# A change to a kernel

A Trainium2 kernel in Tile. Each change is traced through the code before it is run; then its result is given, and at the end why.

## The inputs

From the reference program:

~~~python
D_MODEL = 1024
BATCH = 1
SEQ = 1024
DEPTH = 1
DEC_BATCH = 8
DEC_SEQ = 4
PAST_LEN = 4096
PAGE_SIZE = 128
ATTN_WIDTH = D_MODEL // 2
HEAD_DIM = 64
N_HEADS = ATTN_WIDTH // HEAD_DIM
N_KV_HEADS = 2
GROUP = N_HEADS // N_KV_HEADS
KV_WIDTH = N_KV_HEADS * HEAD_DIM
WINDOW = 128
POOL_WIDTH = D_MODEL - ATTN_WIDTH
POOL_WINDOWS = (2, 4, 8, 16)
N_POOL_GROUPS = len(POOL_WINDOWS)
POOL_GROUP_WIDTH = POOL_WIDTH // N_POOL_GROUPS
POOL_STATE = max(POOL_WINDOWS) - 1
IN_WIDTH = ATTN_WIDTH + 2 * KV_WIDTH + POOL_WIDTH
MIX_WIDTH = ATTN_WIDTH + POOL_WIDTH
D_FF = ((8 * D_MODEL + 3 * 256 - 1) // (3 * 256)) * 256
PLE_DIM = 256
EPS = 1e-6
kernel_name = "hymba_pool_swa_sink_decoder_step"
_drawn_inputs = setup_inputs
def setup_inputs(seed: int = 0) -> dict:
    key = jax.random.key(seed)
    ks = jax.random.split(key, 24)
    f32 = jnp.float32
    def nrm(k, shape, scale):
        return jax.random.normal(k, shape, f32) * scale
    def gain(k, shape):
        return 1.0 + 0.1 * jax.random.normal(k, shape, f32)
    return {
        "x_prompt": nrm(ks[0], (BATCH, SEQ, D_MODEL), 1.0),
        "x_sample": nrm(ks[1], (DEC_BATCH, DEC_SEQ, D_MODEL), 1.0),
        "p_prompt": nrm(ks[2], (DEPTH, BATCH, SEQ, PLE_DIM), 1.0),
        "p_sample": nrm(ks[3], (DEPTH, DEC_BATCH, DEC_SEQ, PLE_DIM), 1.0),
        "cache_k": nrm(ks[4], (DEPTH, DEC_BATCH, WINDOW, N_KV_HEADS, HEAD_DIM), 1.0),
        "cache_v": nrm(ks[5], (DEPTH, DEC_BATCH, WINDOW, N_KV_HEADS, HEAD_DIM), 1.0),
        "state_pool": nrm(ks[6], (DEPTH, DEC_BATCH, POOL_STATE, POOL_WIDTH), 1.0),
        "norm_mix_pre": gain(ks[7], (DEPTH, D_MODEL)),
        "norm_mix_post": gain(ks[8], (DEPTH, D_MODEL)),
        "norm_ffn_pre": gain(ks[9], (DEPTH, D_MODEL)),
        "norm_ffn_post": gain(ks[10], (DEPTH, D_MODEL)),
        "w_in": nrm(ks[11], (DEPTH, D_MODEL, IN_WIDTH), D_MODEL ** -0.5),
        "w_out": nrm(ks[12], (DEPTH, MIX_WIDTH, D_MODEL), MIX_WIDTH ** -0.5),
        "attn_sinks": nrm(ks[13], (DEPTH, N_HEADS), 0.5),
        "w_pool": nrm(ks[14], (DEPTH, N_POOL_GROUPS, POOL_GROUP_WIDTH, POOL_GROUP_WIDTH), POOL_GROUP_WIDTH ** -0.5),
        "pool_scale": gain(ks[15], (DEPTH, POOL_WIDTH)),
        "w_gate": nrm(ks[16], (DEPTH, D_MODEL, D_FF), D_MODEL ** -0.5),
        "w_up": nrm(ks[17], (DEPTH, D_MODEL, D_FF), D_MODEL ** -0.5),
        "w_down": nrm(ks[18], (DEPTH, D_FF, D_MODEL), D_FF ** -0.5),
        "w_ple": nrm(ks[19], (DEPTH, PLE_DIM, D_MODEL), PLE_DIM ** -0.5),
        "w_ple_gate": nrm(ks[20], (DEPTH, D_MODEL, D_MODEL), D_MODEL ** -0.5),
    }
def setup_inputs(seed=0):
    import zlib
    import numpy as np
    out = dict(_drawn_inputs(seed))
    spreads = {}
    factors = {'attn_sinks': 8.0}
    for name, (base, spread) in spreads.items():
        noise = np.random.default_rng([zlib.crc32(name.encode()), seed]).standard_normal(out[name].shape)
        drawn = base * np.exp(spread * noise) if base else spread * noise
        out[name] = __import__('jax').numpy.asarray(drawn.astype(out[name].dtype))
    for name, factor in factors.items():
        out[name] = (out[name] * factor).astype(out[name].dtype)
    return out
~~~

## The kernel

This version passes the check below. Parts that the changes do not touch are left out, as marked.

~~~python
from contextlib import ExitStack
import numpy as np
import concourse.bass as bass
import concourse.tile as tile
from concourse import mybir
from concourse._compat import with_exitstack
from concourse.masks import make_identity
F32 = mybir.dt.float32
F32R = mybir.dt.float32r
AF = mybir.ActivationFunctionType
ALU = mybir.AluOpType
AX = mybir.AxisListType
P = 128
D = 1024
KC = D // P
SEQ = 1024
NDEC, DSEQ = 8, 4
T = SEQ + NDEC * DSEQ
G = 3
N = T // G
NS = (N,) * G
OFF = tuple(N * g for g in range(G + 1))
NX = N
TB = 3
WIN = 128
NB = SEQ // WIN
PW = (2, 4, 8, 16)
PST = 15
FFC = 22
SLAB = 2
NSLAB = FFC // SLAB
AHEAD = 5
LOOK = 4
PLE = 256
EPS = 1e-6
NEG = -1.0e30
UPRE = 16
UEXT = PST + DSEQ
ULEN = UPRE + SEQ + NDEC * UEXT
W_PAIRS = 4
W_RAW = 3
WARM = 8
A_SLOTS = 28
# ... lines 44 to 75 left out
):
    nc = tc.nc
    te, ve, se, ge = nc.tensor, nc.vector, nc.scalar, nc.gpsimd
    cpool = ctx.enter_context(tc.tile_pool(name="cpool", bufs=1))
    wpool = ctx.enter_context(tc.tile_pool(name="wpool", bufs=1))
    apool = ctx.enter_context(tc.tile_pool(name="apool", bufs=1))
    spool = ctx.enter_context(tc.tile_pool(name="spool", bufs=2))
    psum = ctx.enter_context(tc.tile_pool(name="psum", bufs=8, space=bass.MemoryType.PSUM))
    dpool = ctx.enter_context(tc.tile_pool(name="dpool", bufs=1, space=bass.MemoryType.DRAM))
    cnt = [0]
    def nm(s):
        cnt[0] += 1
        return f"{s}{cnt[0]}"
    def act_tile(shape, dt=F32, s="a"):
        return apool.tile(shape, dt, tag="a", bufs=A_SLOTS, name=nm(s))
    def half(g, dt=F32, s="h"):
        return act_tile([P, 4, NS[g]], dt, s)
    pinned = [False]
    def mt(out, src):
        ins = te.transpose(out, src, ident)
        if pinned[0]:
            tc.keep_in_program_order(ins)
    def mm(*args, **kw):
        ins = te.matmul(*args, **kw)
        if pinned[0]:
            tc.keep_in_program_order(ins)
    def bank():
        return psum.tile([P, 512], F32, tag="b", name=nm("b"))
    def tmp(n, s="t", dt=F32):
        return spool.tile([P, n], dt, tag="tmp", bufs=6, name=nm(s), padded_shape=[P, NX])
    def const(shape, src=None, s="c", dt=F32):
        t = cpool.tile(shape, dt, name=nm(s))
        if src is not None:
            nc.scalar.dma_start(t, src)
        return t
    gn = const([P, 4, KC], gains)
    psc, skp, skd = const([P, 4]), const([P, 8]), const([P, 2])
    ident = const([P, P])
    make_identity(nc, ident)
    ones = const([P, P])
    ge.memset(ones, 1.0)
    ones_r = const([P, P], dt=F32R)
    ge.tensor_copy(ones_r, ones)
# ... lines 119 to 121 left out
    fixed = [False]
    def fix(ins):
        if fixed[0]:
            tc.keep_in_program_order(ins)
    def split(hi, lo, src):
        fix(se.copy(hi, src))
        fix(ve.tensor_tensor(lo, src, hi.bitcast(F32), op=ALU.subtract))
    raws, pairs = {}, {}
    def w_load(j):
        if j >= len(plan) or j in raws:
            return
        src, shape = plan[j]
        t = wpool.tile(shape, F32, tag="wr", bufs=W_RAW, name=nm("wr"))
        nc.sync.dma_start(t, src)
        raws[j] = t
    def w_tile(shape, s):
        return wpool.tile(shape, F32R, tag="wp", bufs=2 * W_PAIRS, name=nm(s))
    def w_split(j, home=None):
        if j >= len(plan) or j in pairs:
            return
        w_load(j)
        shape = plan[j][1]
        hi, lo = (home(shape, F32R) if home else w_tile(shape, s) for s in ("wh", "wl"))
        split(hi, lo, raws[j])
        pairs[j] = (hi, lo)
    def weights(j, ahead=W_PAIRS - 1):
        for i in range(j, j + ahead + 1):
            w_split(i)
            w_load(i + 1)
        return pairs[j]
    def add_plan(src, shape):
        plan.append((src, shape))
        return len(plan) - 1
    U0 = [add_plan(w_in[6 + c], [P, KC, P]) for c in range(4)]
    WK = add_plan(w_in[0], [P, KC, P])
    WV = add_plan(w_in[1], [P, KC, P])
    WQ = [add_plan(w_in[2 + c], [P, KC, P]) for c in range(4)]
    WOP = [add_plan(w_out_a[1, j], [P, 4, 256]) for j in range(2)]
    WOA, WO = [], []
    for _ in range(2):
        WOA.append([add_plan(w_out_a[0, j], [P, 4, 256]) for j in range(2)])
        WO.append([None] * 4 + [add_plan(w_out_b[m], [P, KC, P]) for m in range(4)])
    WALK = [(s, (2,)) for s in range(AHEAD)]
    WALK += [(s, (0, 1, 2)) for s in range(AHEAD, NSLAB)]
    WALK += [(s, (0, 1)) for s in range(AHEAD)]
    ITEMS = []
    def item(kind, *js):
        ITEMS.append((kind, js))
        return len(ITEMS) - 1
    def direct_item(src, shape):
        return item("direct", add_plan(src, shape))
    WGU, WD = [], []
    for s, gs in WALK:
        pairs_of = []
        for i in range(SLAB):
            c = SLAB * s + i
            jg = direct_item(w_gu[c, 0], [P, KC, P])
            if 0 not in gs:
                ju = direct_item(w_gu[c, 1], [P, KC, P])
            if i == 0 and WD:
                last_s = WALK[len(WD) - 1][0]
                WD[-1] = [direct_item(w_dn[last_s, j], [P, SLAB, 512]) for j in range(2)]
            if 0 in gs:
                ju = direct_item(w_gu[c, 1], [P, KC, P])
            js = item("sums", ITEMS[jg][1][0], ITEMS[ju][1][0]) if 0 in gs else None
            pairs_of.append((jg, ju, js))
        WGU.append(pairs_of)
        WD.append(None)
    WPE = [[], []]
    def plan_ple(n, m):
        wp = direct_item(w_ple[m // 4], [P, 2, 512]) if m % 4 == 0 else WPE[n][-1][0]
        WPE[n].append((wp, direct_item(w_pg[m], [P, KC, P])))
    FIRST = 1
    for m in range(FIRST):
        plan_ple(0, m)
    WD[-1] = [direct_item(w_dn[WALK[-1][0], j], [P, SLAB, 512]) for j in range(2)]
    for m in range(FIRST, KC):
        plan_ple(0, m)
    PAIRS = ((1, 0), (3, 2), (5, 4), (7, 6))
    W1 = {a: WPE[0][a] if a == KC - 1 else None for a, _ in PAIRS}
    wp1 = WPE[0][-1][0]
    wp0 = None
    for a in (5, 3, 1):
        if a == 3:
            wp0 = item("home", add_plan(w_ple[0], [P, 2, 512]))
        W1[a] = (wp0 if a < 4 else wp1), direct_item(w_pg[a], [P, KC, P])
    W2 = {}
    for a, b in PAIRS:
        ja = ITEMS[W1[a][1]][1][0] if a == 1 else add_plan(w_pg[a], [P, KC, P])
        jb = add_plan(w_pg[b], [P, KC, P])
        if a == 5:
            wp0 = item("home", add_plan(w_ple[1], [P, 2, 512]))
        W2[a] = wp0, item("half", jb), item("sums", ja, jb)
    made = {}
    def need(k, ahead=LOOK):
        for i in range(len(made), min(k + ahead + 1, len(ITEMS))):
            kind, js = ITEMS[i]
            if kind in ("direct", "home"):
                w_split(js[0], act_tile if kind == "home" else None)
                made[i] = pairs[js[0]]
            elif kind == "half":
                w_load(js[0])
                t = w_tile([P, KC, P], "w2")
                made[i] = t[:, 0:4, :], t[:, 4:8, :]
                split(*made[i], raws[js[0]][:, 4:8, :])
            else:
                for j in js:
                    w_load(j)
                made[i] = w_sums(*(raws[j] for j in js))
            for kind, js in ITEMS[i + 1 : i + 3]:
                for j in js:
                    w_load(j)
        return made[k]
    def gemm(ps, ops, start=True, stop=True):
        last = len(ops) - 1
        for i, (wh, wl, xh, xl) in enumerate(ops):
            mm(ps, wh, xh, start=start and i == 0, stop=False)
            mm(ps, wh, xl, start=False, stop=False)
            mm(ps, wl, xh, start=False, stop=stop and i == last)
    def ops8(w, xs):
        wh, wl = w
        return [
            (wh[:, k, :], wl[:, k, :], xs[k // 4][0][:, k % 4, :], xs[k // 4][1][:, k % 4, :])
            for k in range(KC)
        ]
    ordered = [True]
    def order(ins):
        if ordered[0]:
            tc.keep_in_program_order(ins)
    def rstd_steps(acc, wait=14, even=False):
        n = acc.shape[1]
        at = (0, P, n - P)
        sm = bank()
        for i, lo in enumerate(at + at[2:] * even):
            mm(sm[:, i : i + 1], acc[:, lo : lo + P], ones[:, 0:1], start=True, stop=True)
        sd = spool.tile([P, TB], F32, tag="sd", name=nm("sd"))
        se.activation(sd, sm[:, :TB], AF.Sqrt, bias=epst, scale=1.0 / D)
        ve.reciprocal(sd, sd)
        hl = spool.tile([P, 2, TB], F32R, tag="hl", name=nm("hl"))
        ve.tensor_copy(hl[:, 0], sd)
        ve.tensor_tensor(hl[:, 1], sd, hl[:, 0].bitcast(F32), op=ALU.subtract)
        dg = spool.tile([P, 2, 3 * P], F32R, tag="dg", name=nm("dg"))[:, :, :n]
        f = hl.bitcast(F32)
        rest = n - 2 * P
        dg1 = lambda: ve.tensor_tensor(
            dg[:, :, : 2 * P].rearrange("p h (i k) -> p h i k", k=P),
            ident.unsqueeze(1).unsqueeze(1).to_broadcast([P, 2, 2, P]),
            f[:, :, 0:2].unsqueeze(3).to_broadcast([P, 2, 2, P]),
            op=ALU.mult,
        )
        dg2 = lambda: ve.tensor_tensor(
            dg[:, :, 2 * P :],
            ident[:, P - rest :].unsqueeze(1).to_broadcast([P, 2, rest]),
            f[:, :, 2:3].to_broadcast([P, 2, rest]),
            op=ALU.mult,
        )
        order(dg1())
        order(dg2())
        yield 6, wait
        ps = bank()
        for h in range(2):
            mm(ps[:, :n], ones_r, dg[:, h], start=h == 0, stop=h == 1)
        return ps[:, :n]
    def acc_tile(g):
        return spool.tile([P, NS[g]], F32, tag=f"acc{g}", bufs=1, name=nm("acc"))
    def sum_halves(sqs, g):
        a, b = sqs
        add = ve.tensor_tensor(a, a, b, op=ALU.add)
        if g == 1:
            order(add)
        ve.tensor_tensor(a[:, 0:2, :], a[:, 0:2, :], a[:, 2:4, :], op=ALU.add)
        acc = acc_tile(g)
        ve.tensor_tensor(acc, a[:, 0, :], a[:, 1, :], op=ALU.add)
        return acc
    def bc4(r):
        return r.unsqueeze(1).to_broadcast([P, 4, r.shape[1]])
    def load(dst, src):
        tc.keep_in_program_order(nc.sync.dma_start(dst, src))
    tc.keep_in_program_order(se.activation(const([P, 1]), epst, AF.Sqrt))
    warm = bank()
    for _ in range(WARM):
        te.matmul(warm[:, :P], ones, ones, start=True, stop=True)
    xr = {}
    def x_load(g, h, n=1):
        xr[g, h] = half(g, s="xr")
        for c in range(0, 4, 4 // n):
            cs = slice(c, c + 4 // n)
            k = slice(4 * h + c, 4 * h + c + 4 // n)
            load(xr[g, h][:, cs, :], x[:, k, OFF[g] : OFF[g + 1]])
    xs, acc1, r1 = [[None] * 2 for _ in range(G)], [None] * G, [None] * G
    def x_operand(g, h, behind=False):
        t = xr[g, h]
        hi, lo = half(g, F32R), half(g, F32R)
        for c in range(4):
            gc = gn[:, 0, 4 * h + c : 4 * h + c + 1]
            fix(se.activation(hi[:, c, :], t[:, c, :], AF.Identity, scale=gc))
            ins = ve.scalar_tensor_tensor(
                lo[:, c, :], t[:, c, :], gc, hi[:, c, :].bitcast(F32), op0=ALU.mult, op1=ALU.subtract
            )
            (order if behind else fix)(ins)
        xs[g][h] = hi, lo
    def x_squares(g):
        sqs = [xr[g, h] for h in range(2)]
        for t in sqs:
            fix(se.activation(t, t, AF.Square))
        acc1[g] = sum_halves(sqs, g)
    def u_load(c, h):
        j = U0[c]
        if h == 0:
            shape = plan[j][1]
            raws[j] = act_tile(shape) if c == 3 else wpool.tile(shape, F32, tag="wr", bufs=W_RAW, name=nm("wr"))
        load(raws[j][:, 4 * h : 4 * h + 4, :], plan[j][0][:, 4 * h : 4 * h + 4, :])
    def u_split(c, h):
        j = U0[c]
        if h == 0:
            pairs[j] = w_tile(plan[j][1], "wh"), w_tile(plan[j][1], "wl")
        split(*(t[:, 4 * h : 4 * h + 4, :] for t in pairs[j]), raws[j][:, 4 * h : 4 * h + 4, :])
# ... lines 339 to 365 left out
    for dst, src in ((psc, pscale), (skp, sink_p), (skd, sink_d)):
        load(dst, src)
    wpl = wpool.tile([P, 4, P], F32, tag="wr", bufs=W_RAW, name="wpl")
    nc.sync.dma_start(wpl, w_pool)
    mixp, mixa = [None] * G, [None] * G
    def mix_tiles(g):
        return half(g, F32R, "mh"), half(g, F32R, "ml")
# ... lines 373 to 381 left out
    def toks(a, g):
        lo, hi = UPRE + OFF[g], UPRE + min(SEQ, OFF[g + 1])
        parts = [(a[:, lo:hi], slice(0, hi - lo))]
        if hi - lo < NS[g]:
            d = a[:, UPRE + SEQ : ULEN].rearrange("p (b t) -> p b t", t=UEXT)
            parts.append((d[:, :, PST:], slice(hi - lo, NS[g])))
        return parts
    def like(a, v):
        return a.rearrange("p (b t) -> p b t", t=DSEQ) if len(v.shape) == 3 else a
# ... lines 391 to 395 left out
    def u_decode(c):
        return us[c][:, UPRE + SEQ : ULEN].rearrange("p (b t) -> p b t", t=UEXT)
    def u_prod(c, g, h):
        if h == 0:
            ups[c, g] = bank()
        ps = ups[c, g][:, : NS[g]]
        wh, wl = pairs[U0[c]]
        xh, xl = xs[g][h]
        for k in range(4):
            mm(ps, wh[:, 4 * h + k, :], xh[:, k, :], start=h == 0 and k == 0, stop=False)
            mm(ps, wh[:, 4 * h + k, :], xl[:, k, :], start=False, stop=False)
        for k in range(4):
            mm(ps, wl[:, 4 * h + k, :], xh[:, k, :], start=False, stop=h == 1 and k == 3)
    def u_evict(c, g):
        for v, cols in toks(us[c], g):
            ve.tensor_tensor(v, like(ups[c, g][:, cols], v), like(r1[g][:, cols], v), op=ALU.mult)
    def u_norm(steps, g):
        try:
            next(steps)
        except StopIteration as e:
            se.copy(acc1[g], e.value)
            r1[g] = acc1[g]
# ... lines 418 to 425 left out
    x_operand(2, 0, behind=True)
# ... lines 427 to 478 left out
    def u_mix(c):
        for g in range(G):
            ps = bank()
            hi, lo = mixp[g][0][:, c, :], mixp[g][1][:, c, :]
            gemm(ps[:, : NS[g]], [(wplh[:, c, :], wpll[:, c, :], hi, lo)])
            gc = psc[:, c : c + 1]
            se.activation(hi, ps[:, : NS[g]], AF.Identity, scale=gc)
            ve.scalar_tensor_tensor(lo, ps[:, : NS[g]], gc, hi.bitcast(F32), op0=ALU.mult, op1=ALU.subtract)
# ... lines 487 to 506 left out
    QS = P + DSEQ
# ... lines 508 to 520 left out
        ps = bank()
# ... lines 522 to 529 left out
    ps = bank()
# ... lines 531 to 534 left out
        at = lo_tok
# ... lines 536 to 546 left out
    def softmax(t, nh, scale, sk, nsk):
        mx = spool.tile([P, nh], F32, tag="mx", name=nm("mx"))
        ve.tensor_reduce(mx, t, axis=AX.X, op=ALU.max)
        nmx = spool.tile([P, nh], F32, tag="nmx", name=nm("nmx"))
        ve.scalar_tensor_tensor(nmx, mx, -scale, nsk, op0=ALU.mult, op1=ALU.min)
        es = spool.tile([P, nh], F32, tag="es", name=nm("es"))
        ve.tensor_tensor(es, sk, nmx, op=ALU.add)
        se.activation(es, es, AF.Exp)
        sm = spool.tile([P, nh], F32, tag="sm", name=nm("sm"))
# ... lines 556 to 559 left out
        ve.tensor_tensor(sm, sm, es, op=ALU.add)
        ve.reciprocal(sm, sm)
        nk = t.shape[2]
        ge.tensor_tensor(t, t, sm.unsqueeze(2).to_broadcast([P, nh, nk]), op=ALU.mult)
    def m4(i, n=4):
        return am[:, i, :].unsqueeze(1).to_broadcast([P, n, WIN])
    def v4(a):
        return a.rearrange("p (c k) -> p c k", k=WIN)
# ... lines 568 to 570 left out
        first = (b - w + 1) * WIN
# ... lines 572 to 622 left out
        for cols, hs in heads:
            for o, qs in zip(os2, halves):
                mm(o[cols, :256], vmix[:, b, cols], ptx[:, hs, qs], start=True, stop=False)
        for kv, (cols, hs) in enumerate(heads):
# ... lines 627 to 634 left out
    NK = WIN + NDEC * DSEQ
# ... lines 636 to 639 left out
    def dscores():
        t = act_tile([P, 2, NK])
        kvs = [(kv, slice(64 * kv, 64 * kv + 64), bank()) for kv in range(2)]
        for b in range(NDEC):
            for _, rows, ps in kvs:
                mm(ps[:, :WIN], qm[rows, b * P : (b + 1) * P], ckt[rows, b, :], start=b == 0, stop=b == NDEC - 1)
        for _, rows, ps in kvs:
            mm(ps[:, WIN:NK], qd[rows], kT[rows, SEQ:], start=True, stop=True)
        for kv, _, ps in kvs:
            ve.tensor_tensor(t[:, kv, :], ps[:, :NK], dmt[:, kv, :], op=ALU.add)
        softmax(t, 2, 0.125, skd, nskd)
        return t
    def dturned(t):
        pt = act_tile([P, 4, P])
        ps = bank()
        for kv in range(2):
            mt(ps[:, kv * P : (kv + 1) * P], t[:, kv, :WIN])
            mt(ps[: NDEC * DSEQ, (2 + kv) * P : (3 + kv) * P], t[:, kv, WIN:])
        two = ps.rearrange("p (k r) -> p k r", r=P)
        ve.tensor_copy(pt[:, 0:2, :], two[:, 0:2, :])
        ve.tensor_copy(pt[: NDEC * DSEQ, 2:4, :], two[: NDEC * DSEQ, 2:4, :])
        return pt
    def dvalues(pt, o):
        heads = [slice(64 * kv, 64 * kv + 64) for kv in range(2)]
        for kv, cols in enumerate(heads):
# ... lines 665 to 675 left out
    def out_pool(m, g):
        wh, wl = weights(WOP[m // 2], 1)
        cols = slice((m % 2) * P, (m % 2 + 1) * P)
        ps = bank()
        hi, lo = mixp[g]
        gemm(ps[:, : NS[g]], [(wh[:, k, cols], wl[:, k, cols], hi[:, k, :], lo[:, k, :]) for k in range(4)])
        se.copy(ys[g][0][:, m, :], ps[:, : NS[g]])
    acc = [acc_tile(g) for g in range(G)]
    def squares_into(acc_g, src, first):
        if first:
            se.activation(acc_g, src, AF.Square)
        else:
            sq = tmp(src.shape[-1], "sq")
            se.activation(sq, src, AF.Square)
            ve.tensor_tensor(acc_g, acc_g, sq, op=ALU.add)
    def out_attn(m, g):
        wh, wl = weights(WOA[g != 2][m // 2], 1)
        cols = slice((m % 2) * P, (m % 2 + 1) * P)
        ps = bank()
        hi, lo = mixa[g]
        gemm(ps[:, : NS[g]], [(wh[:, k, cols], wl[:, k, cols], hi[:, k, :], lo[:, k, :]) for k in range(4)])
        yv = ys[g][0][:, m, :]
        ve.tensor_tensor(yv, yv, ps[:, : NS[g]], op=ALU.add)
        squares_into(acc[g], yv, m == 0)
        se.activation(yv, yv, AF.Identity, scale=gn[:, 1, m : m + 1])
    def out_proj(m, g):
        w = weights(WO[g != 2][m], 0)
        ps = bank()
        if ys[g][1] is None:
            ys[g][1] = half(g, s="y")
        gemm(ps[:, : NS[g]], ops8(w, [mixa[g], mixp[g]]))
        se.activation(ys[g][1][:, m - 4, :], ps[:, : NS[g]], AF.Identity, scale=gn[:, 1, m : m + 1])
        squares_into(acc[g], ps[:, : NS[g]], False)
    fill = [(out_pool, m, g) for m in range(4) for g in (2, 0, 1)]
    fill += [(out_attn, m, 2) for m in range(4)] + [(out_proj, m, 2) for m in range(4, KC)]
    def filler(n):
        for _ in range(n):
            if fill:
                f, *at = fill.pop(0)
                f(*at)
# ... lines 716 to 749 left out
    x1d = [[dpool.tile([P, 4, NS[g]], F32, name=nm("x1d")) for _ in range(2)] for g in range(G)]
    fs = [None, None, []]
    now, dve = [0.0], [0.0]
    chains = []
    share = [0.6]
    def turn(n):
        now[0] += n
        for ch in [ch for ch in chains if ch[2]] or list(chains):
            while ch in chains and ch[1] <= now[0]:
                try:
                    load, wait = next(ch[0])
                except StopIteration:
                    chains.remove(ch)
                    break
                dve[0] = max(dve[0], now[0]) + load / share[0]
                ch[1] = dve[0] + wait
    def chain(steps, wait=0, alone=False):
        chains.append([steps, now[0] + wait, alone])
    def finish(ch_list):
        for ch in ch_list:
            for _ in ch[0]:
                pass
            chains.remove(ch)
    def ffn_steps(g):
        r = yield from rstd_steps(acc[g])
        for yh, xh in zip(ys[g], x1[g]):
            ve.tensor_tensor(yh, yh, bc4(r), op=ALU.mult)
            ve.tensor_tensor(xh, xh, yh, op=ALU.add)
            se.activation(yh, xh, AF.Square)
            yield 20, 0
        yield 0, 13
        acc2 = sum_halves(ys[g], g)
        yield 20, 6
        r = yield from rstd_steps(acc2, even=g == 1)
        for h in range(2):
            nc.sync.dma_start(x1d[g][h], x1[g][h])
            for c in range(4):
                k = 4 * h + c
                ve.scalar_tensor_tensor(
                    ys[g][h][:, c, :], x1[g][h][:, c, :], gn[:, 2, k : k + 1], r, op0=ALU.mult, op1=ALU.mult
                )
            yield 14, 0
            if (g, h) == (1, 0):
                t_sum("T1")
                yield 20, 0
            else:
                op = f_operand(ys[g][h], g)
                yield 10, 0
                if g == 2:
                    fs[2].append(op)
                else:
                    f7[f"B{h + 1}{g + 1}"] = op
        if g == 1:
            for name in ("T3", "T2", "T4"):
                t_sum(name)
                yield 20, 0
    def f_operand(src, g):
        hi, lo = half(g, F32R, "fh"), half(g, F32R, "fl")
        split(hi, lo, src)
        return hi, lo
    f7 = {}
    def t_sum(name):
        (b11, b21), (b12, b22) = ys[0], ys[1]
        out, a, b = {
            "T1": (b11, b12, b11),
            "T3": (b12, b22, b12),
            "T2": (b22, b22, b11),
            "T4": (b21, b21, b22),
        }[name]
        ve.tensor_tensor(out, a, b, op=ALU.subtract)
        f7[name] = f_operand(out, 0)
    pinned[0] = True
    chain(ffn_steps(2), 8, alone=True)
# ... lines 823 to 826 left out
    for m in range(4, KC):
        weights(WO[1][m], 0)
    for m in range(4, KC):
        out_proj(m, 0)
        turn(24)
    chain(ffn_steps(0), 19)
    for m in range(4, KC):
        out_proj(m, 1)
        need(0, m - 4)
        turn(24)
    chain(ffn_steps(1), 19)
    finish(chains[:-2])
    share[0] = 0.45
    hid = [None] * G
    new_hid = [None] * G
    def hid_put(g, slot, ht):
        split(new_hid[g][:, slot, :], new_hid[g][:, SLAB + slot, :], ht)
    def w_sums(a1, a2):
        a11, a12, a21, a22 = a1[:, 0:4, :], a1[:, 4:8, :], a2[:, 0:4, :], a2[:, 4:8, :]
        for out, a, b, op in (
            (a22, a21, a22, ALU.add),
            (a21, a11, a21, ALU.subtract),
            (a11, a22, a11, ALU.subtract),
            (a12, a12, a11, ALU.subtract),
        ):
            ge.tensor_tensor(out, a, b, op=op)
        two = []
        for src in (a1, a2):
            hl = w_tile([P, KC, P], "sh"), w_tile([P, KC, P], "sl")
            split(*hl, src)
            two.append(hl)
        (s24, s31) = two
        return {"S2": quarter(s24, 0), "S4": quarter(s24, 1), "S3": quarter(s31, 0), "S1": quarter(s31, 1)}
    def ops4(w, x):
        return [(w[0][:, k, :], w[1][:, k, :], x[0][:, k, :], x[1][:, k, :]) for k in range(4)]
    def quarter(w, h):
        return tuple(t[:, 4 * h : 4 * h + 4, :] for t in w)
    def gate_up(items, slot, gs, pending):
        ig, iu, is_ = items
        n = N
        def product(w, x):
            ps = bank()
            gemm(ps[:, :n], ops4(w, x))
            turn(12)
            return ps[:, :n]
        def direct(w):
            ps = bank()
            gemm(ps[:, :n], ops8(w, fs[2]))
            turn(24)
            return ps[:, :n]
        def add(out, a, ps):
            ve.tensor_tensor(out, a, ps, op=ALU.add)
        wg = need(ig)
        if 0 in gs:
            p1 = tmp(n, "p1")
            se.copy(p1, product(quarter(wg, 0), f7["B11"]))
        if 2 in gs:
            sl = tmp(n, "sl")
            se.activation(sl, direct(wg), AF.Silu)
        if 0 in gs:
            c11 = tmp(n, "c11")
            add(c11, p1, product(quarter(wg, 1), f7["B21"]))
            se.activation(c11, c11, AF.Silu)
        if pending and 0 in gs:
            pending()
        wu = need(iu)
        if 2 in gs:
            ve.tensor_tensor(sl, sl, direct(wu), op=ALU.mult)
        for g in gs:
            if slot == 0:
                new_hid[g] = half(g, F32R, "hid")
        if 2 in gs:
            hid_put(2, slot, sl)
        if pending and 0 not in gs:
            pending()
        if 0 not in gs:
            return
        if 2 not in gs:
            p4 = product(quarter(wu, 1), f7["T4"])
        s = need(is_)
        add(p1, p1, product(s["S2"], f7["T2"]))
        u3 = tmp(n, "u3")
        add(u3, p1, product(s["S3"], f7["T3"]))
        c21 = tmp(n, "c21")
        if 2 in gs:
            p4 = product(quarter(wu, 1), f7["T4"])
        add(c21, u3, p4)
        ve.tensor_tensor(c21, c21, c11, op=ALU.mult)
        hid_put(0, slot, c21)
        p5 = product(s["S1"], f7["T1"])
        add(u3, u3, p5)
        add(p1, p1, p5)
        add(p1, p1, product(s["S4"], f7["B22"]))
        se.activation(p1, p1, AF.Silu)
        ve.tensor_tensor(u3, u3, p1, op=ALU.mult)
        hid_put(1, slot, u3)
    os_ = [None] * G
    def down(n, m, g):
        wh, wl = need(WD[n][m // 4], 0 if n == len(WALK) - 1 else LOOK)
        cols = slice((m % 4) * P, (m % 4 + 1) * P)
        ps = bank()
        v = ps[:, : NS[g]]
        gemm(v, [(wh[:, k, cols], wl[:, k, cols], hid[g][:, k, :], hid[g][:, SLAB + k, :]) for k in range(SLAB)])
        turn(6)
        if os_[g] is None:
            os_[g] = [half(g, s="o") for h in range(2)]
        o = os_[g][m // 4][:, m % 4, :]
        if (g, m) not in begun:
            begun.add((g, m))
            se.copy(o, v)
        else:
            ve.tensor_tensor(o, o, v, op=ALU.add)
    begun = set()
    x2 = [[None] * 2 for _ in range(G)]
    x2s = [None] * G
    pls = [None] * G
    acc3 = [None] * G
    def last_down(n, m, g):
        down(n, m, g)
        if m == 0:
            acc3[g] = acc_tile(g)
        squares_into(acc3[g], os_[g][m // 4][:, m % 4, :], m == 0)
    e7 = {}
    def e_sum(name):
        (b11, b21), (b12, b22) = x2[0], x2[1]
        (t1, t3), (t2, t4) = os_[0], os_[1]
        out, a, b = {
            "T1": (t1, b12, b11),
            "T3": (t3, b22, b12),
            "T2": (t2, b22, t1),
            "T4": (t4, b21, t2),
        }[name]
        ve.tensor_tensor(out, a, b, op=ALU.subtract)
        e7[name] = f_operand(out, 0)
    def ple_steps(g):
        pl = half(g, F32R, "pl")
        pls[g] = pl[:, 0:2, :], pl[:, 2:4, :]
        for k in range(2):
            pr = tmp(NS[g], "pr")
            nc.sync.dma_start(pr, p[:, k, OFF[g] : OFF[g + 1]])
            split(pl[:, k, :], pl[:, 2 + k, :], pr)
        x2s[g] = []
        for h in range(2):
            x2[g][h] = half(g, s="x2")
            nc.sync.dma_start(x2[g][h], x1d[g][h])
        r = yield from rstd_steps(acc3[g], 28)
        behind = tc.keep_in_program_order if g == 2 else lambda ins: ins
        for h in range(2):
            yh, xh = os_[g][h], x2[g][h]
            behind(ve.tensor_tensor(yh, yh, bc4(r), op=ALU.mult))
            for c in range(4):
                k = 4 * h + c
                behind(
                    ve.scalar_tensor_tensor(
                        xh[:, c, :], yh[:, c, :], gn[:, 3, k : k + 1], xh[:, c, :], op0=ALU.mult, op1=ALU.add
                    )
                )
                if g == 2 and c % 2:
                    yield 6, 0
            yield 12 if g == 2 else 24, 0
            if g == 2:
                x2s[g].append(f_operand(xh, g))
            elif (g, h) != (1, 0):
                e7[f"B{h + 1}{g + 1}"] = f_operand(xh, g)
            yield 10, 0
        if g == 1:
            for name in ("T1", "T2", "T3", "T4"):
                e_sum(name)
                yield 20, 0
    END = len(WALK) - 1
    def downs(n):
        s, gs = WALK[n]
        hid[:] = old_hid
        for half_m in (range(4), range(4, KC)):
            for g in (2, 0, 1):
                for m in half_m:
                    if g in gs:
                        (last_down if g == 2 and s == NSLAB - 1 else down)(n, m, g)
        if s == NSLAB - 1:
            share[0] = 0.1
            chain(ple_steps(2), 19)
    for n, (s, gs) in enumerate(WALK):
        if n == AHEAD:
            finish(list(chains))
        old_hid = list(new_hid)
        for i in range(SLAB):
            gate_up(WGU[n][i], i, gs, (lambda: downs(n - 1)) if i == 0 and n else None)
    finish(list(chains))
    share[0] = 0.7
    early = {}
    def embed(wp, m, g):
        ph, pl = pls[g]
        wh, wl = need(wp)
        cols = slice((m % 4) * P, (m % 4 + 1) * P)
        pp = bank()
        gemm(pp[:, :N], [(wh[:, k, cols], wl[:, k, cols], ph[:, k, :], pl[:, k, :]) for k in range(2)])
        turn(6)
        return pp[:, :N]
    def embed_early(wp, m, g, tiles=[None, None]):
        if m % 4 == 0:
            tiles[m // 4] = half(g, s="pp")
        v = tiles[m // 4][:, m % 4, :]
        se.copy(v, embed(wp, m, g))
        early[m, g] = v
    def ple_end(gate, wp, m, g):
        pp = early.pop((m, g)) if (m, g) in early else embed(wp, m, g)
        sg = tmp(N, "sg")
        se.activation(sg, gate, AF.Sigmoid)
        xm = x2[g][m // 4][:, m % 4, :]
        ve.tensor_tensor(sg, sg, pp, op=ALU.mult)
        yo = tmp(N, "yo")
        ve.tensor_tensor(yo, sg, xm, op=ALU.add)
        nc.sync.dma_start(y_o[:, m, OFF[g] : OFF[g + 1]], yo)
    def ple_out(m, g):
        wp, w = WPE[0][m]
        need(wp)
        pg = bank()
        gemm(pg[:, :N], ops8(need(w), x2s[g]))
        turn(24)
        ple_end(pg[:, :N], wp, m, g)
    def product(w, x):
        ps = bank()
        gemm(ps[:, :N], ops4(w, x))
        turn(12)
        return ps[:, :N]
    p1s = []
    def ple_first(a):
        wp, w = W1[a]
        need(wp)
        wg = need(w)
        if not p1s:
            p1s.append(half(0, s="p1"))
        p1 = p1s[0][:, a // 2, :]
        se.copy(p1, product(quarter(wg, 0), e7["B11"]))
        c11 = tmp(N, "c11")
        ve.tensor_tensor(c11, p1, product(quarter(wg, 1), e7["B21"]), op=ALU.add)
        ple_end(c11, wp, a, 0)
    def ple_rest(a, b):
        wp, w, js = W2[a]
        p1 = p1s[0][:, a // 2, :]
        def add(out, x, ps):
            ve.tensor_tensor(out, x, ps, op=ALU.add)
# ... lines 1069 to 1076 left out
        u3 = tmp(N, "u3")
        add(u3, p1, product(s["S3"], e7["T3"]))
        if early_s4:
            add(p1, p1, s4)
        c21 = tmp(N, "c21")
        add(c21, u3, p4)
        ple_end(c21, wp, b, 0)
        p5 = product(s["S1"], e7["T1"])
        add(u3, u3, p5)
        add(p1, p1, p5)
        ple_end(u3, wp, b, 1)
        if not early_s4:
            add(p1, p1, product(s["S4"], e7["B22"]))
        ple_end(p1, wp, a, 1)
    hid[:] = new_hid
    for m in range(FIRST):
        ple_out(m, 2)
    for m in range(KC):
        last_down(END, m, 0)
    chain(ple_steps(0), 24)
    for m in range(KC):
        last_down(END, m, 1)
    chain(ple_steps(1), 54)
    for m in range(FIRST):
        embed_early(WPE[0][m][0], m, 0)
    for m in range(FIRST, KC):
        ple_out(m, 2)
        embed_early(WPE[0][m][0], m, 0)
    finish(chains[:1])
    for a in (7, 5, 3, 1):
        ple_first(a)
    for m in range(4):
        embed_early(W1[1][0], m, 1)
    finish(list(chains))
    for a, b in PAIRS:
        ple_rest(a, b)
_OUTS = [
    ("y", (P, KC, T)),
    ("kp", (P, WIN)),
    ("vp", (P, P)),
# ... lines 1117 to 1130 left out
    tiles = lambda w: w.reshape(w.shape[0] // P, P, w.shape[1] // P, P).transpose(2, 1, 0, 3)
# ... lines 1132 to 1164 left out
def kernel(**inputs):
# ... lines 1166 to 1169 left out
    for name, a in _layout(inputs).items():
        arrays[f"in_{name}_dram"] = a
        args.append(nc.dram_tensor(f"in_{name}_dram", a.shape, mybir.dt.from_np(a.dtype), kind="ExternalInput").ap())
    for name, shape in _OUTS:
        args.append(nc.dram_tensor(f"out_{name}_dram", shape, F32, kind="ExternalOutput").ap())
# ... lines 1175 to 1191 left out
~~~

## The check

Each version is built for the chip and then run in the instruction-level simulator with its race detector on. The run must end, and the outputs must be finite and agree with the reference within bounds. A version can fail by a data race, a semaphore race, a deadlock, NaN or inf, wrong values, a read of memory that it has not written, or a refusal by the build. The simulator fills memory that was never written with NaN and refuses most reads of bytes that still belong to an earlier tile. Tile gives a tile its slot at its first write; tiles of one tag take their slots in the order in which the code first writes them, while other ready work may be reordered; a deadlock over slots is found when the kernel is built. The race detector takes semaphore waits and drains, with what follows from them, as order. Queue order serves between TensorE's matmuls and transposes, except in the row-tile case below; on another engine it does not order a compute instruction's write after an earlier compute instruction's read, whatever the distance. It also counts as data races, when nothing orders them, two engines on one PSUM bank and 32-partition quadrant, reads included; two matmuls from different row tiles of one tiling mode into one bank and quadrant; and two Pool instructions in which different Q7 cores both read or both write the same 16 partitions, the cores being counted from each operand's start partition. A wait on an engine's compute instruction covers its earlier compute instructions. Most reads of SBUF or PSUM bytes last written under another tensor's name are refused, padding included.

## Change 1, to the kernel above

~~~diff
--- before.py
+++ after.py
@@ -102,7 +102,9 @@
     def bank():
         return psum.tile([P, 512], F32, tag="b", name=nm("b"))
     def tmp(n, s="t", dt=F32):
-        return spool.tile([P, n], dt, tag="tmp", bufs=6, name=nm(s), padded_shape=[P, NX])
+        return spool.tile([P, n], dt, tag="tmp", bufs=5, name=nm(s), padded_shape=[P, NX])
+    def kept(s):
+        return spool.tile([P, N], F32, tag="hk", bufs=4, name=nm(s))
     def const(shape, src=None, s="c", dt=F32):
         t = cpool.tile(shape, dt, name=nm(s))
         if src is not None:
@@ -161,9 +163,10 @@
     for _ in range(2):
         WOA.append([add_plan(w_out_a[0, j], [P, 4, 256]) for j in range(2)])
         WO.append([None] * 4 + [add_plan(w_out_b[m], [P, KC, P]) for m in range(4)])
-    WALK = [(s, (2,)) for s in range(AHEAD)]
-    WALK += [(s, (0, 1, 2)) for s in range(AHEAD, NSLAB)]
-    WALK += [(s, (0, 1)) for s in range(AHEAD)]
+    FIRST2 = tuple(range(NSLAB - 2 * AHEAD + 1, NSLAB, 2))
+    WALK = [(s, (2,)) for s in FIRST2]
+    WALK += [(s, (0, 1) if s in FIRST2 else (0, 1, 2)) for s in range(NSLAB)]
+    LAST2 = max(n for n, (_, gs) in enumerate(WALK) if 2 in gs)
     ITEMS = []
     def item(kind, *js):
         ITEMS.append((kind, js))
@@ -178,7 +181,7 @@
             jg = direct_item(w_gu[c, 0], [P, KC, P])
             if 0 not in gs:
                 ju = direct_item(w_gu[c, 1], [P, KC, P])
-            if i == 0 and WD:
+            if i == 0 and WD and 2 in WALK[len(WD) - 1][1]:
                 last_s = WALK[len(WD) - 1][0]
                 WD[-1] = [direct_item(w_dn[last_s, j], [P, SLAB, 512]) for j in range(2)]
             if 0 in gs:
@@ -187,15 +190,22 @@
             pairs_of.append((jg, ju, js))
         WGU.append(pairs_of)
         WD.append(None)
+    SETS = [list(range(i, min(i + 2, NSLAB))) for i in range(0, NSLAB, 2)]
+    QUARTER = {"P1": "11", "P2": "12", "P4": "22"}
+    FIVE, TWO = ("P1", "P4", "P2", "S3", "S2"), ("S1", "S4")
+    OPERAND = {"P1": "B11", "P2": "B21", "P4": "T4", "S2": "T2", "S3": "T3", "S1": "T1", "S4": "B22"}
+    STEPS = [(k, (0, 1)) for k in FIVE + TWO]
+    STEPS += [(k, at) for at in ((2, 3), (4, 5)) for k in FIVE]
+    STEPS += [(k, (2, 3, 4, 5)) for k in TWO]
+    WDN = {}
+    for k, at in STEPS:
+        for e in at:
+            WDN[k, e] = item("quarter" if k in QUARTER else "dsum", k, e, at if e == at[-1] else ())
     WPE = [[], []]
     def plan_ple(n, m):
         wp = direct_item(w_ple[m // 4], [P, 2, 512]) if m % 4 == 0 else WPE[n][-1][0]
         WPE[n].append((wp, direct_item(w_pg[m], [P, KC, P])))
-    FIRST = 1
-    for m in range(FIRST):
-        plan_ple(0, m)
-    WD[-1] = [direct_item(w_dn[WALK[-1][0], j], [P, SLAB, 512]) for j in range(2)]
-    for m in range(FIRST, KC):
+    for m in range(KC):
         plan_ple(0, m)
     PAIRS = ((1, 0), (3, 2), (5, 4), (7, 6))
     W1 = {a: WPE[0][a] if a == KC - 1 else None for a, _ in PAIRS}
@@ -213,6 +223,35 @@
             wp0 = item("home", add_plan(w_ple[1], [P, 2, 512]))
         W2[a] = wp0, item("half", jb), item("sums", ja, jb)
     made = {}
+    quarters = {}
+    def q_load(q, e):
+        if (q, e) not in quarters:
+            n = len(SETS[e])
+            shape = [P, n, 512]
+            if q == "11":
+                t = wpool.tile(shape, F32, tag="wr", bufs=W_RAW, name=nm("wq"))
+            else:
+                t = act_tile(shape, s="wq")
+            s0 = SETS[e][0]
+            row, col = int(q[1]) - 1, int(q[0]) - 1
+            nc.sync.dma_start(t, w_dn[s0 : s0 + n, col, :, row, :].rearrange("s p n -> p s n"))
+            quarters[q, e] = t
+        return quarters[q, e]
+    def q_loads(kind, js):
+        for q in {"P1": ("11",), "P4": ("22", "21"), "P2": ("12",)}.get(js[0], ()):
+            q_load(q, js[1])
+    def q_split(t):
+        hl = w_tile(t.shape, "qh"), w_tile(t.shape, "ql")
+        split(*hl, t)
+        return hl
+    def q_sum(k, e):
+        out, a, b, op = {
+            "S1": ("22", "21", "22", ALU.add),
+            "S3": ("21", "11", "21", ALU.subtract),
+            "S2": ("11", "22", "11", ALU.subtract),
+            "S4": ("12", "12", "11", ALU.subtract),
+        }[k]
+        ge.tensor_tensor(q_load(out, e), q_load(a, e), q_load(b, e), op=op)
     def need(k, ahead=LOOK):
         for i in range(len(made), min(k + ahead + 1, len(ITEMS))):
             kind, js = ITEMS[i]
@@ -224,13 +263,25 @@
                 t = w_tile([P, KC, P], "w2")
                 made[i] = t[:, 0:4, :], t[:, 4:8, :]
                 split(*made[i], raws[js[0]][:, 4:8, :])
+            elif kind == "quarter":
+                made[i] = q_split(q_load(QUARTER[js[0]], js[1]))
+                for n in {"P4": ("S1", "S3", "S2"), "P2": ("S4",)}.get(js[0], ()):
+                    for e in js[2]:
+                        q_sum(n, e)
+            elif kind == "dsum":
+                out = {"S1": "22", "S3": "21", "S2": "11", "S4": "12"}[js[0]]
+                made[i] = q_split(q_load(out, js[1]))
             else:
                 for j in js:
                     w_load(j)
                 made[i] = w_sums(*(raws[j] for j in js))
             for kind, js in ITEMS[i + 1 : i + 3]:
-                for j in js:
-                    w_load(j)
+                if kind not in ("quarter", "dsum"):
+                    for j in js:
+                        w_load(j)
+            for kind, js in ITEMS[i + 1 : i + 7]:
+                if kind in ("quarter", "dsum"):
+                    q_loads(kind, js)
         return made[k]
     def gemm(ps, ops, start=True, stop=True):
         last = len(ops) - 1
@@ -837,10 +888,41 @@
     chain(ffn_steps(1), 19)
     finish(chains[:-2])
     share[0] = 0.45
-    hid = [None] * G
-    new_hid = [None] * G
-    def hid_put(g, slot, ht):
-        split(new_hid[g][:, slot, :], new_hid[g][:, SLAB + slot, :], ht)
+    hid, new_hid = [None], [None]
+    staged = {}
+    spilled = {}
+    def hid_put(slot, ht):
+        split(new_hid[0][:, slot, :], new_hid[0][:, SLAB + slot, :], ht)
+    def stage(key, pair, src):
+        e = next(i for i, ps in enumerate(SETS) if pair in ps)
+        i = SETS[e].index(pair)
+        if (key, e) not in staged:
+            staged[key, e] = act_tile([P, 2, 2, N], F32R, "st")
+        t = staged[key, e]
+        split(t[:, 0, i, :], t[:, 1, i, :], src)
+        if i == len(SETS[e]) - 1:
+            d = dpool.tile([P, 2, 2, N], F32, name=nm("xd"))
+            nc.sync.dma_start(d[:, :, : i + 1], t[:, :, : i + 1].bitcast(F32))
+            spilled[key, e] = d
+    evens = []
+    def pair_put(pair, slot, h0, h1):
+        def sub(out, a, b):
+            ve.tensor_tensor(out, a, b, op=ALU.subtract)
+        if slot == 0:
+            stage("B11", pair, h0)
+            sub(h0, h1, h0)
+            stage("T1", pair, h0)
+            evens[:] = h0, h1
+            return
+        t1, b12 = evens
+        stage("B21", pair, h0)
+        stage("B22", pair, h1)
+        sub(t1, h1, t1)
+        stage("T2", pair, t1)
+        sub(h0, h0, t1)
+        stage("T4", pair, h0)
+        sub(b12, h1, b12)
+        stage("T3", pair, b12)
     def w_sums(a1, a2):
         a11, a12, a21, a22 = a1[:, 0:4, :], a1[:, 4:8, :], a2[:, 0:4, :], a2[:, 4:8, :]
         for out, a, b, op in (
@@ -861,7 +943,7 @@
         return [(w[0][:, k, :], w[1][:, k, :], x[0][:, k, :], x[1][:, k, :]) for k in range(4)]
     def quarter(w, h):
         return tuple(t[:, 4 * h : 4 * h + 4, :] for t in w)
-    def gate_up(items, slot, gs, pending):
+    def gate_up(items, pair, slot, gs, pending):
         ig, iu, is_ = items
         n = N
         def product(w, x):
@@ -892,11 +974,10 @@
         wu = need(iu)
         if 2 in gs:
             ve.tensor_tensor(sl, sl, direct(wu), op=ALU.mult)
-        for g in gs:
+        if 2 in gs:
             if slot == 0:
-                new_hid[g] = half(g, F32R, "hid")
-        if 2 in gs:
-            hid_put(2, slot, sl)
+                new_hid[0] = half(2, F32R, "hid")
+            hid_put(slot, sl)
         if pending and 0 not in gs:
             pending()
         if 0 not in gs:
@@ -905,34 +986,34 @@
             p4 = product(quarter(wu, 1), f7["T4"])
         s = need(is_)
         add(p1, p1, product(s["S2"], f7["T2"]))
-        u3 = tmp(n, "u3")
+        u3 = kept("u3")
         add(u3, p1, product(s["S3"], f7["T3"]))
-        c21 = tmp(n, "c21")
+        c21 = kept("c21")
         if 2 in gs:
             p4 = product(quarter(wu, 1), f7["T4"])
         add(c21, u3, p4)
         ve.tensor_tensor(c21, c21, c11, op=ALU.mult)
-        hid_put(0, slot, c21)
         p5 = product(s["S1"], f7["T1"])
         add(u3, u3, p5)
         add(p1, p1, p5)
         add(p1, p1, product(s["S4"], f7["B22"]))
         se.activation(p1, p1, AF.Silu)
         ve.tensor_tensor(u3, u3, p1, op=ALU.mult)
-        hid_put(1, slot, u3)
+        pair_put(pair, slot, c21, u3)
     os_ = [None] * G
-    def down(n, m, g):
-        wh, wl = need(WD[n][m // 4], 0 if n == len(WALK) - 1 else LOOK)
+    def down(n, m):
+        wh, wl = need(WD[n][m // 4])
         cols = slice((m % 4) * P, (m % 4 + 1) * P)
         ps = bank()
-        v = ps[:, : NS[g]]
-        gemm(v, [(wh[:, k, cols], wl[:, k, cols], hid[g][:, k, :], hid[g][:, SLAB + k, :]) for k in range(SLAB)])
+        v = ps[:, : NS[2]]
+        h = hid[0]
+        gemm(v, [(wh[:, k, cols], wl[:, k, cols], h[:, k, :], h[:, SLAB + k, :]) for k in range(SLAB)])
         turn(6)
-        if os_[g] is None:
-            os_[g] = [half(g, s="o") for h in range(2)]
-        o = os_[g][m // 4][:, m % 4, :]
-        if (g, m) not in begun:
-            begun.add((g, m))
+        if os_[2] is None:
+            os_[2] = [half(2, s="o") for h in range(2)]
+        o = os_[2][m // 4][:, m % 4, :]
+        if m not in begun:
+            begun.add(m)
             se.copy(o, v)
         else:
             ve.tensor_tensor(o, o, v, op=ALU.add)
@@ -941,11 +1022,79 @@
     x2s = [None] * G
     pls = [None] * G
     acc3 = [None] * G
-    def last_down(n, m, g):
-        down(n, m, g)
-        if m == 0:
+    def finished(m, g):
+        first = acc3[g] is None
+        if first:
             acc3[g] = acc_tile(g)
-        squares_into(acc3[g], os_[g][m // 4][:, m % 4, :], m == 0)
+        o = os_[g][m // 4][:, m % 4, :]
+        squares_into(acc3[g], o, first)
+        se.activation(o, o, AF.Identity, scale=gn[:, 3, m : m + 1])
+    sums7 = {}
+    xops = {}
+    def x_get(n):
+        if n < len(STEPS):
+            k, at = STEPS[n]
+            for e in at:
+                key = OPERAND[k]
+                if (key, e) not in xops:
+                    w = len(SETS[e])
+                    t = act_tile([P, 2, 2, N], F32R, "xo")
+                    nc.sync.dma_start(t[:, :, :w].bitcast(F32), spilled[key, e][:, :, :w])
+                    xops[key, e] = t
+    def down7(n):
+        k, at = STEPS[n]
+        final = n >= len(STEPS) - len(FIVE + TWO)
+        for i in range(n, n + 2):
+            x_get(i)
+        if k not in sums7:
+            sums7[k] = half(0, s="u")
+            if len(sums7) == len(FIVE + TWO):
+                os_[0] = [sums7["P2"], sums7["P4"]]
+                os_[1] = [sums7["P1"], sums7["S3"]]
+        banks = [bank() for _ in range(4)] if len(at) > 2 else [None] * 4
+        def part(j, e):
+            wh, wl = need(WDN[k, e], 2)
+            x = xops[OPERAND[k], e]
+            cols = slice(j * P, (j + 1) * P)
+            ops = [(wh[:, i, cols], wl[:, i, cols], x[:, 0, i, :], x[:, 1, i, :]) for i in range(len(SETS[e]))]
+            gemm(banks[j][:, :N], ops, e == at[0], e == at[-1])
+            turn(3 * len(ops))
+        if len(at) > 2:
+            for e in at[:-1]:
+                for j in range(4):
+                    part(j, e)
+        for j in range(4):
+            if len(at) > 2:
+                part(j, at[-1])
+            else:
+                banks[j] = bank()
+                for e in at:
+                    part(j, e)
+            v = banks[j][:, :N]
+            u = {q: t[:, j, :] for q, t in sums7.items()}
+            def add(out, a, b):
+                ve.tensor_tensor(out, a, b, op=ALU.add)
+            if n < len(FIVE + TWO):
+                se.copy(u[k], v)
+                continue
+            add(u[k], u[k], v)
+            if not final:
+                continue
+            if k == "P2":
+                add(u["P2"], u["P1"], u["P2"])
+                finished(j, 0)
+            elif k == "S2":
+                add(u["P1"], u["P1"], u["S2"])
+                add(u["S3"], u["S3"], u["P1"])
+                add(u["P4"], u["P4"], u["S3"])
+                finished(4 + j, 0)
+            elif k == "S1":
+                add(u["S3"], u["S3"], u["S1"])
+                add(u["P1"], u["P1"], u["S1"])
+                finished(4 + j, 1)
+            elif k == "S4":
+                add(u["P1"], u["P1"], u["S4"])
+                finished(j, 1)
     e7 = {}
     def e_sum(name):
         (b11, b21), (b12, b22) = x2[0], x2[1]
@@ -970,20 +1119,11 @@
             x2[g][h] = half(g, s="x2")
             nc.sync.dma_start(x2[g][h], x1d[g][h])
         r = yield from rstd_steps(acc3[g], 28)
-        behind = tc.keep_in_program_order if g == 2 else lambda ins: ins
         for h in range(2):
             yh, xh = os_[g][h], x2[g][h]
-            behind(ve.tensor_tensor(yh, yh, bc4(r), op=ALU.mult))
-            for c in range(4):
-                k = 4 * h + c
-                behind(
-                    ve.scalar_tensor_tensor(
-                        xh[:, c, :], yh[:, c, :], gn[:, 3, k : k + 1], xh[:, c, :], op0=ALU.mult, op1=ALU.add
-                    )
-                )
-                if g == 2 and c % 2:
-                    yield 6, 0
-            yield 12 if g == 2 else 24, 0
+            ve.tensor_tensor(yh, yh, bc4(r), op=ALU.mult)
+            ve.tensor_tensor(xh, xh, yh, op=ALU.add)
+            yield 20, 0
             if g == 2:
                 x2s[g].append(f_operand(xh, g))
             elif (g, h) != (1, 0):
@@ -993,26 +1133,26 @@
             for name in ("T1", "T2", "T3", "T4"):
                 e_sum(name)
                 yield 20, 0
-    END = len(WALK) - 1
     def downs(n):
-        s, gs = WALK[n]
         hid[:] = old_hid
-        for half_m in (range(4), range(4, KC)):
-            for g in (2, 0, 1):
-                for m in half_m:
-                    if g in gs:
-                        (last_down if g == 2 and s == NSLAB - 1 else down)(n, m, g)
-        if s == NSLAB - 1:
-            share[0] = 0.1
-            chain(ple_steps(2), 19)
+        for m in range(KC):
+            down(n, m)
+            if n == LAST2:
+                finished(m, 2)
     for n, (s, gs) in enumerate(WALK):
         if n == AHEAD:
             finish(list(chains))
         old_hid = list(new_hid)
         for i in range(SLAB):
-            gate_up(WGU[n][i], i, gs, (lambda: downs(n - 1)) if i == 0 and n else None)
+            first = i == 0 and n and 2 in WALK[n - 1][1]
+            gate_up(WGU[n][i], s, i, gs, (lambda: downs(n - 1)) if first else None)
+        if n == len(WALK) - 1:
+            x_get(0)
+    share[0] = 0.3
+    chain(ple_steps(2), 24)
+    for n in range(len(STEPS) - 2):
+        down7(n)
     finish(list(chains))
-    share[0] = 0.7
     early = {}
     def embed(wp, m, g):
         ph, pl = pls[g]
@@ -1088,21 +1228,15 @@
         if not early_s4:
             add(p1, p1, product(s["S4"], e7["B22"]))
         ple_end(p1, wp, a, 1)
-    hid[:] = new_hid
-    for m in range(FIRST):
-        ple_out(m, 2)
+    chain(ple_steps(0), 24)
+    down7(len(STEPS) - 2)
+    down7(len(STEPS) - 1)
+    share[0] = 0.7
+    chain(ple_steps(1), 24)
     for m in range(KC):
-        last_down(END, m, 0)
-    chain(ple_steps(0), 24)
-    for m in range(KC):
-        last_down(END, m, 1)
-    chain(ple_steps(1), 54)
-    for m in range(FIRST):
-        embed_early(WPE[0][m][0], m, 0)
-    for m in range(FIRST, KC):
         ple_out(m, 2)
         embed_early(WPE[0][m][0], m, 0)
-    finish(chains[:1])
+    finish(chains[:-1])
     for a in (7, 5, 3, 1):
         ple_first(a)
     for m in range(4):
~~~

### Trace

1. Hunks in order.
- `tmp` goes from 6 to 5 bufs; `kept` adds tag "hk", 4 bufs of [P, 352] F32.
- `WALK` becomes five walks with group 2 only, then s = 0..10. `LAST2` is added, and `WD` is planned only after a walk holding group 2.
- `SETS`, `STEPS` and `WDN` add "quarter" and "dsum" items. The `FIRST` items go.
- `q_load`, `q_loads`, `q_split` and `q_sum` appear. Quarter "11" uses tag "wr", the other quarters tag "a", the splits tag "wp".
- `need` handles both kinds and prefetches quarters over `ITEMS[i + 1 : i + 7]`.
- `hid` covers group 2 only. `stage`/`pair_put` split into "a" tiles and spill to DRAM tiles "xd".
- `gate_up` ends in `pair_put`; `down` serves group 2.
- `finished`, `x_get` and `down7` are new, using four banks for long steps.
- `ple_steps` takes a pre-scaled `os_`; the driver order at the end changes.

2. Space. The change adds 4 × 1408 − 1408 = 4224 bytes per partition. Printed pools: "a" 28 × 5632 = 157,696; "wp" 8 × 4096 = 32,768; "wr" 12,288; tmp 7,040; hk 5,632; acc 4,224; dg 6,144; ident, ones and ones_r 1,536. The sum is 227,328, plus a few hundred bytes of small tiles, against 229,376 active bytes. The Trainium skill (SBUF) gives 224 KiB active and about 208 KiB with the descriptor scratch reserved. The version before the change passes at about 223,100 by the same count, so the scratch behind the 208 KiB is evidently not charged in full here. Constants in omitted lines remain uncounted, so a refusal is possible but not shown.

3. Algebra of the quarters. `q_sum` gives S1 = 21+22 into "22", S3 = 11−21 into "21", S2 = S1−11 into "11", S4 = 12−S2 into "12". That matches `w_sums`. S1, S3 and S2 run after the last P4 split of a group, and P1 was split before P4. S4 runs after the P2 split. The operands P1·B11, P2·B21, P4·T4, S2·T2, S3·T3, S1·T1 and S4·B22 match `gate_up`.

4. Sums of the hidden blocks. Slot 0 stages B11 = h0 and T1 = h1−h0. Slot 1 has t1 = T1 and b12 = the even h1. T2 = h1−t1 = B22−T1, T4 = h0−T2 = B21−T2, T3 = h1−b12. The "hk" tag holds u3 and c21 for two slots, four tiles, and `bufs=4` covers them.

5. Partial set. `SETS[5]` is `[10]`. `stage` writes i = 0 and stores `:1`; `x_get` loads `:w` with w = 1; `part` uses `range(1)`. No unwritten bytes are read. The name "xd" is written by the DMA in `stage` before `x_get` reads it: `x_get(0)` follows the last walk.

6. Final combination in `down7`. P2 ends as P1+P2 = C11 (m = j, g = 0). P4 ends as U3+P4 = C21. S3+S1 = C22 and P1+S1+S4 = C12. `os_[0] = [P2, P4]` and `os_[1] = [P1, S3]` agree with this. Four open accumulations sit in four separate banks, so one `first_mm` cannot clear another's bits.

7. The raw-weight tag. `W_RAW = 3` slots serve both `w_load` and quarter "11". Can these tiles be given slots in code order? WALK[15] is (10, (0, 1)). WALK[14] is (9, (0, 1, 2)), so its `WD` items fall into walk 15. With b as the index of `WDN["P1", 0]`, the items before it are: jg0 = b−8, wd0 = b−7, wd1 = b−6, ju0 = b−5, js0 = b−4, jg1 = b−3, ju1 = b−2, js1 = b−1. Then come P1,0 at b and P1,1 at b+1.

8. The loop of `need` run by hand, raw loads first (`i + 1 : i + 3`), then quarters (`i + 1 : i + 7`).
- i = b−6 (wd1): ju0 is in `raws` already or is loaded now. The slice b−5..b reaches P1,0, so `q_load("11", 0)` writes a "wr" tile, 11_0.
- i = b−5 (ju0): the raws of b−4 and b−3 put jg1 in "wr". The slice b−4..b+1 reaches P1,1, so 11_1 is written to "wr".
- i = b−4 (js0): `w_sums` uses jg0 and ju0; then b−3 and b−2 load ju1 into "wr".
The order on "wr" is therefore jg0, wd0, wd1, ju0, 11_0, jg1, 11_1, ju1.

9. Slots. wd0 and wd1 are freed by their splits, so ju0 and 11_0 enter beside jg0. js0 frees jg0 and ju0; jg1 and 11_1 take them. Now 11_0, jg1 and 11_1 hold all three slots, and ju1 needs one.
- jg1 is not freed by its direct split, because `item("sums", ...)` names the same raw and js1 does `made[i] = w_sums(*(raws[j] for j in js))` over jg1 and ju1 together.
- 11_0 is read by its P1 split, by S3 and S2, and by S4 ("12", "12", "11"). It is last read by the S2,0 split at item b+8. 11_1 lasts until b+9.

10. Can 11_0 leave before ju1 arrives? Its S2 split writes "wp" tiles, first written after the "wp" tiles of ju1 (`w_split`) and js1 (`w_tile([P, KC, P], "sh")`). Both of those need ju1. Tiles of one tag keep code order, so the eight "wp" slots cannot be taken out of turn. Nor can ju1 enter before 11_1, since 11_1 is written first in code. The cycle is ju1 → release of jg1 or 11_0 or 11_1 → js1 or the S2 splits → ju1.

11. Does any line break it? `w_load` reaches ju1 early only through the `i + 1 : i + 3` slice or a sums item, and neither is before i = b−4. `weights` touches other plan entries. Quarters "22", "21" and "12" take tag "a" and free nothing here.

12. Later trips on "wr". 11_5 at the item 19 places after b waits for 11_2, freed by the S2 split 22 places after b. Nothing between them needs 11_5, so that wait resolves by itself.

13. Weighing. `ple_rest` is partly omitted and is not needed for this. The step-2 space total is close, but its unseen part cannot be added up. The "wr" cycle is certain on every schedule, with four tiles live for three slots. The forecast is that scheduling stalls on the slot for ju1 of the last walk, and the build reports a deadlock.

Verdict before the run: it deadlocks (chance of passing: 4 in 100).

### Result

The version deadlocked.

~~~text
DeadlockException: Deadlock detected!
Tile wr1281_8121 (needed by I-8122, InstDMACopy from kernel.py::137) is waiting for a slot of tag 'wr' of pool 'wpool' (bufs=3); all of that tag's slots are held by wq1259_7972, wq1264_8008, wr1263_8006.
If the tiles on a line above must be live at the same time, raise bufs= for their tag or give some of them another tag.
  line 1309, in kernel: with tile.TileContext(nc) as tc:
~~~

## Trying a fix

Steps 8 to 10 found this fault. `wr1281_8121` is ju1; `wq1259_7972`, `wr1263_8006` and `wq1264_8008` are 11_0, jg1 and 11_1 in the three slots. The quarter slice's `i + 7` sets it off. A repair must write ju1 before either quarter; shortening the slice adds no space.

~~~diff
--- before.py
+++ after.py
@@ -280,5 +280,5 @@
                     for j in js:
                         w_load(j)
-            for kind, js in ITEMS[i + 1 : i + 7]:
+            for kind, js in ITEMS[i + 1 : i + 5]:
                 if kind in ("quarter", "dsum"):
                     q_loads(kind, js)
~~~

With `i + 5`, item b−4 loads ju1 first and only then reaches P1,0, so the order becomes jg1, ju1, 11_0, 11_1. js0 makes room for ju1 and 11_0, and js1 for 11_1. Later quarters only move later. The remaining risks are tag "a", which reaches exactly 28 live tiles in several `down7` steps, and the tight SBUF total with unseen constants. Counts of both favour a pass, without certainty. Chance of passing: 74 in 100.

The patched version passed the check.

One sentence of the try asked for too much: a repair need not write ju1 before either quarter. With `i + 6` the order would be jg1, 11_0, ju1, 11_1, and three slots hold jg1, 11_0 and ju1 until js1 makes room for 11_1, so on 'wr' it is enough that ju1 comes before 11_1; that slice was not run. Another tag for the quarters would be a different repair.

The run confirms that the shorter slice frees the order on 'wr' and that no second fault hides behind it in the check; the patched version was not run on a chip. The patch cures the fault for the check. It gives up two items of lookahead for every quarter, not only for "11". The other quarters lie in tag "a", so a shorter slice for "11" alone is another place to mend, untested.

## Why change 1 failed

The rule is the message's own: a tile of a full tag needs a holder whose last use does not wait for that tile. Before the change 'wr' served raw weights through the FFN walks, asked for at most two items ahead, so both tiles of a `w_sums` got their slots before anything later. The longer quarter slice let tiles with late last reads in between them.

On a chip. The build stops while the instructions are being ordered, so no program exists and nothing reaches a chip.

The trace in hindsight. The forecast was right. Steps 8 to 10 decided it, and their item order, first writes and last reads recount as written.

Step 2's sum recounts to 227,328 bytes but left the omitted constants open, and its remark that the descriptor scratch is not charged in full was an inference. The patched version keeps the pools and their `bufs`, so the space doubt is settled for the check. It also keeps every quarter "11" in 'wr', so the wait between 11_5 and 11_2 that step 12 called harmless is borne out, though 11_5 is now asked for two items later.

To carry over. When a change puts a long-lived tile into a tag that also feeds a prefetch, list that tag's first writes in code order at the point where the two meet, and check, for each tile of the list, that the slots hold it together with every earlier tile whose last read needs it. Here jg1, 11_0 and 11_1 all needed ju1, which makes four tiles for three slots. Compare the lookahead lengths, here six items against two.
